# A change to a kernel

A Trainium2 kernel in raw Bass. Each change is traced through the code before it is run; then its result is given, and at the end why.

## The inputs

From the reference program:

~~~python
D_MODEL = 1024
BATCH = 1
SEQ = 256
DEPTH = 2
DEC_BATCH = 8
DEC_SEQ = 4
PAST_LEN = 2048
PAGE_SIZE = 128
D_MIX = D_MODEL
GROUP_W = D_MIX // 4
H_A = 4
HD_A = GROUP_W // H_A
CONV_W = 4
LRU_C = 8.0
H_B = 4
DK_B = GROUP_W // H_B
DV_B = GROUP_W // H_B
H_C = 4
DK_C = GROUP_W // H_C
DV_C = GROUP_W // H_C
H_D = 4
DK_D = GROUP_W // H_D
DV_D = GROUP_W // H_D
CHUNK = 64
ROPE_BASE = 10000.0
D_FF = 2816
N_EXPERTS = 8
TOP_K = 2
D_FF_EXPERT = 1408
N_DENSE = (DEPTH + 1) // 2
N_MOE = DEPTH // 2
ALPHA = (2.0 * DEPTH) ** 0.25
BETA = (8.0 * DEPTH) ** -0.25
LN_EPS = 1e-5
HEAD_EPS = 1e-6
NEG_BIG = -1e30
LB_FLOOR = 1e-30
PROJ_SIZES = (GROUP_W, GROUP_W,
              H_B * DK_B, H_B * DK_B, H_B * DV_B, H_B * DV_B, H_B, H_B,
              H_C * DK_C, H_C * DK_C, H_C * DV_C, H_C * DV_C,
              H_D * DK_D, H_D * DK_D, H_D * DV_D, H_D * DV_D)
D_IN = sum(PROJ_SIZES)
kernel_name = 'hybrid_rglru_mlstm_retnet_hgrn2_decode_step'
~~~

The reference program's inputs, by name, type and shape:

~~~text
x_prompt: float32 [1, 256, 1024]
x_sample: float32 [8, 4, 1024]
state_rglru_h: float32 [2, 8, 256]
state_rglru_conv: float32 [2, 8, 3, 256]
state_mlstm_C: float32 [2, 8, 4, 64, 64]
state_mlstm_n: float32 [2, 8, 4, 64]
state_mlstm_m: float32 [2, 8, 4]
state_ret_S: float32 [2, 8, 4, 64, 64]
state_hgrn_S: float32 [2, 8, 4, 64, 64]
w_in: float32 [2, 1024, 3592]
w_out: float32 [2, 1024, 1024]
ln_mix_g: float32 [2, 1024]
ln_mix_b: float32 [2, 1024]
ln_ffn_g: float32 [2, 1024]
ln_ffn_b: float32 [2, 1024]
conv_w: float32 [2, 4, 256]
conv_b: float32 [2, 256]
lru_wr: float32 [2, 4, 64, 64]
lru_br: float32 [2, 256]
lru_wi: float32 [2, 4, 64, 64]
lru_bi: float32 [2, 256]
lru_lambda: float32 [2, 256]
mlstm_bi: float32 [2, 4]
mlstm_bf: float32 [2, 4]
mlstm_norm_g: float32 [2, 256]
ret_norm_g: float32 [2, 256]
hgrn_lb: float32 [2, 256]
hgrn_norm_g: float32 [2, 256]
ffn_w1: float32 [1, 1024, 2816]
ffn_w3: float32 [1, 1024, 2816]
ffn_w2: float32 [1, 2816, 1024]
moe_router: float32 [1, 1024, 8]
moe_router_b: float32 [1, 8]
moe_w1: float32 [1, 8, 1024, 1408]
moe_w3: float32 [1, 8, 1024, 1408]
moe_w2: float32 [1, 8, 1408, 1024]
~~~

## The kernel

This version passes the check below. Parts that the changes do not touch are left out, as marked.

~~~python
from contextlib import ExitStack
import numpy as np
import concourse.bass as bass
from concourse import mybir
F32 = mybir.dt.float32
U32 = mybir.dt.uint32
ALU = mybir.AluOpType
ACT = mybir.ActivationFunctionType
AX_X = mybir.AxisListType.X
P = 128
D, KT = 1024, 8
SEQ, NB, DSEQ = 256, 8, 4
NS = NB * DSEQ
T = SEQ + NS
DEPTH, GW, NH, HD = 2, 256, 4, 64
# ... lines 16 to 18 left out
NPT = 28
XA, GA, QB, KB, VB, OB, QC, KC, VC, GC, QD, FD, ID, GD = range(0, NPT, 2)
# ... lines 21 to 27 left out
WS = SEQ + P + NS
LEVELS = (64, 32, 16, 8, 4, 2, 1)
NEG = -1e30
# ... lines 31 to 35 left out
SEVEN_GROUPS = ((0, 2), (2, 5), (5, 7))
CAP, NG, GT = 96, 3, 32
HALVES = slice(0, P), slice(P, T)
TH = T // 2
# ... lines 40 to 42 left out
NUP, KH, KD = 11, KT // 2, 11
HALF_OUT, HALF_DOWN = 6, 5
NCH = 4
CH, CO = D_FE // NCH, D // NCH
FT = D_FE // P
SLOT_AT = (((6, 0), (7, 0), (6, T)), ((6, P), (7, P), (7, T)), ((6, SEQ), (7, SEQ), (6, T + P)))
# ... lines 49 to 62 left out
for _name, _n in (("vectors", NVEC), ("state_cols", 160), ("gate_bias", 2 * DEPTH), ("m0", DEPTH * NB),
                  ("router", KT * HR), ("router_bias", NE)):
    COLS[_name] = (sum(n for _, n in COLS.values()), _n)
# ... lines 66 to 72 stand in the diff
x_sum ln_mean_ps ln_sq ln_fold ln_var_ps ln_xc ln_sd ln_xn z_xc dve_chain
y_stored lgp_ps lgp_done logits_ps first_xe xtk_ps xtk_done flag_ready lg_ready xg_zeroed small_zeroed sel_done pos_ps count_ps places_done oh_ready oh_ps
# ... lines 75 to 78 left out
STEPS = {
    "gate_ps": "gates gif mcol mb",
    "gate_dv": "gsb lif abs rows mcol",
    "gate_ac": "exp ln rows mb",
    "lru_ps": "gates",
    "lru_dv": "conv decay om out gelu",
    "lru_ac": "tanh decay sqrt",
    "hg_ps": "L0 L1 L2 L3 L4 L5 L6 L7 L7s vt keys c0 c1 out states var rb",
# ... lines 87 to 93 stand in the diff
    "ml_dv": "qs w01 w23 keys y pstate states ctr vs rr n",
    "ml_ac": "e01 e23 vt sq sd",
    "th_ac": "ga2 ga GD GC OB",
    "mixed": "A D C B",
# ... lines 98 to 112 left out
def shape_tables():
    parts, where, at = [], {}, 0
    def put(name, a):
        nonlocal at
        a = np.asarray(a, np.float32)
        full = np.zeros((P,) + a.shape[1:], np.float32)
        full[:a.shape[0]] = a
        flat = full.reshape(P, -1)
        where[name] = (at, a.shape[0], a.shape[1:])
        parts.append(flat)
        at += flat.shape[1]
    r = np.arange(P)
    put("ident", np.eye(P))
    put("iota8", np.ones((P, 1)) * np.arange(NE)[None])
    put("groupsum", (r[:, None] % HR == np.arange(NE)[None]))
    put("slot0", np.ones((P, 1)) * (CAP * np.arange(NE))[None])
    put("ones", np.ones((P, P)))
    put("lnmean", np.full((P, P), 1.0 / D))
# ... lines 131 to 137 stand in the diff
    rows = r % HD % half
    put("cos", np.cos(ang.astype(np.float64))[rows])
    put("sin", np.sin(ang.astype(np.float64))[rows] * np.where(r % HD < half, -1.0, 1.0)[:, None])
    j = r[:, None]
    i_seq = np.arange(SEQ)[None]
# ... lines 143 to 149 stand in the diff
    w = np.zeros((P, 3, NH))
    w[:, 0] = np.exp(lg[None] * (SEQ - 1 - j))
    w[:, 1] = np.exp(lg[None] * (P - 1 - j))
    w[:, 2] = np.exp(lg[None] * (DSEQ - 1 - j % DSEQ))
    put("retkeyw", w * HD ** -0.5)
# ... lines 155 to 160 left out
        same = j // (2 * s) == r[None] // (2 * s)
# ... lines 162 to 172 left out
def decoder_kernel(nc, A, out, tab, where):
    with ExitStack() as ctx:
        def sb(name, shape):
            return ctx.enter_context(nc.sbuf_tensor(name, shape, F32))
        S = {n: ctx.enter_context(nc.semaphore(n)) for n in SEMAPHORES}
# ... lines 178 to 187 left out
        def ev(tile, l):
            panel = ORDER.index(tile - tile % 2)
            if panel in SEVEN:
                return seven_out(l, panel - SEVEN.start, 1)
            return S["in_ev"], N_IN * l + dense(2 * panel + tile % 2) + 1
# ... lines 193 to 210 left out
        UP = sb("up_slots", [P, 11, 2048])
        OV = sb("overlay", [P, 11264])
        TB = sb("tables", [P, tab.shape[1]])
# ... lines 214 to 220 stand in the diff
        SM = sb("small", [P, 600])
        LC = sb("layer_consts", [P, 16])
        PS = ctx.enter_context(nc.psum_tensor("ps", [P, 8, 512], F32))
        def tb(name):
            at, rows, shape = where[name]
            n = int(np.prod(shape))
            a = TB[0:rows, at:at + n]
            if len(shape) == 2:
                a = a.rearrange("p (a b) -> p a b", a=shape[0])
            return a
        def cut(buf, at, *shape):
            a = buf[:, at:at + int(np.prod(shape))]
            if len(shape) == 2:
                a = a.rearrange("p (a b) -> p a b", a=shape[0])
            if len(shape) == 3:
                a = a.rearrange("p (a b c) -> p a b c", a=shape[0], b=shape[1])
            if len(shape) == 4:
                a = a.rearrange("p (a b c d) -> p a b c d", a=shape[0], b=shape[1], c=shape[2])
            return a
# ... lines 240 to 243 left out
        ident = tb("ident")
        onesc = tb("ones")
        proj = cut(OV, 0, NPT, T)
        mixed = cut(OV, NPT * T, KT, T)
        ROWS = OV[:, (NPT + KT) * T:11264]
        hid = cut(OV, 0, 22, T)
        SQS = [cut(OV, at * T, KT, T) for at in (0, NPT, 0)]
        XS, RSTD, SDEV = (cut(OV, at * T, 1, T)[:, 0] for at in (25, 26, 27))
        scr = UP[:, 6:11, :].rearrange("p a b -> p (a b)")
        XB = [cut(scr, 4410 + 576 * i, 2, T) for i in range(2)]
# ... lines 254 to 263 stand in the diff
        UPW = UPF[:, 0:16 * D_FE].rearrange("p (s n) -> p s n", n=D_FE)
        W1_PAIR = [UPW[:, W1_AT[k]:W1_AT[k] + 2] for k in range(0, KT, 2)]
# ... lines 266 to 293 left out
        UPSUM = [[cut(UPF, 8 * 2048 + 3072 * h + 1024 * i, 2, KH, P) for i in range(3)] for h in range(2)]
        UPB = [UP[:, s:s + 2, :].rearrange("p j (k n) -> p j k n", n=256) for s, _ in UP_SLOTS]
# ... lines 296 to 302 stand in the diff
        DNSUM = cut(UPF, 8 * 2048 - 192 - 3 * KD * P, 3, KD, P)
        WD = [cut(UPF, 2048 * s[0], 2 * KD, 256) for s in DOWN_SLOTS]
        TX = cut(UPF, 3584, 4, KH, TH)
        BLOCKS = [[cut(UPF, at + 512 * j, KH, P) for j in range(7)] for at in SEVEN_AT]
        SEVEN_OUT = [cut(UPF, at, n, TH) for at, n in ((9472, 2), (9760, 3), (6 * 2048 + 9530, 2))]
# ... lines 308 to 310 left out
        PFIN = sb("prompt_states", [P, 3, 2, HD])
        QH = sb("sample_queries", [P, 2, 2, NS])
        GE = sb("end_decay", [P, 2, 1 + NB])
        SC0 = sb("chunk_state", [P, 2, HD])
        N0S = sb("tmp_small", [P, 64])
        rli, rlf, rtmp = ROWS[:, 0:T], ROWS[:, T:2 * T], ROWS[:, 2 * T:3 * T]
        risc = ROWS[:, 3 * T:3 * T + NS]
        rb, rm = SM[:, 0:T], SM[:, T:2 * T]
# ... lines 319 to 325 stand in the diff
        QN, IS = proj[:, GD, 0:2 * NS].rearrange("p (w t) -> p w t", w=2), sb("inter_scale", [P, 2, NS])[:, :, :]
        k_hg, q_hg, b_hg = proj[:, FD:FD + 2], mixed[:, 6:8], proj[:, GA:GA + 2]
        ATALL = mixed[:, 2:6].rearrange("p k t -> p (k t)")
        AT = ATALL[:, 0:2 * NH * P].rearrange("p (c h i) -> p c h i", c=2, h=NH)
        ATs = ATALL[0:NS, 2 * NH * P:2 * NH * P + NH * NS].rearrange("p (h i) -> p h i", h=NH)
# ... lines 331 to 349 left out
        YG = nc.dram_tensor("expert_rows", (NE * CAP, D), F32, kind="Internal").ap()
        block = ctx.enter_context(nc.Block())
# ... lines 352 to 354 left out
            return b[:, :, :, 0], b[:, :, :, 1]
        def right(x, e):
# ... lines 357 to 362 stand in the diff
        def _(sp):
            def x_half_in(i):
                k = slice(4 * i, 4 * i + 4)
# ... lines 366 to 374 left out
            for l in range(DEPTH):
# ... lines 376 to 380 left out
                if l:
                    sp.wait_ge(S["up_ps"], 11)
# ... lines 383 to 387 left out
                for i in range(SEVEN.start):
                    if i >= 2:
                        sp.wait_ge(S["in_ps"], N_IN * l + 2 * i - 2)
# ... lines 391 to 402 left out
                    if i == 3:
                        if l:
                            sp.wait_ge(S["down_ps"], 3)
                        seven_in(0)
                sp.wait_ge(S["in_ps"], N_IN * l + 2 * SEVEN.start)
                seven_in(1)
                for q in range(2, N_SEVEN):
                    sp.wait_ge(*seven_group("sx_pe", l, q - 2, 2))
                    seven_in(q)
                    if q == 4:
                        sp.wait_ge(*mark("ml_ps", "states", l))
                        refill(5, ("out", l, 3), w_out[l][3])
                sp.wait_ge(*seven_group("sx_pe", l, N_SEVEN - 2, 2))
                refill(3, ("in", l, len(ORDER) - 1), w_in[l][len(ORDER) - 1])
                sp.wait_ge(*seven_group("sx_pe", l, N_SEVEN - 1, 2))
# ... lines 418 to 422 left out
                sp.wait_ge(S["in_ps"], N_IN * (l + 1))
# ... lines 424 to 426 left out
                if l == 0:
                    for n in range(1, NUP):
                        if n == 1:
                            sp.wait_ge(*mark("mixed", "B", 0))
                        elif n == 2:
                            sp.wait_ge(S["out_ps"], 2)
                        elif n > 2:
                            sp.wait_ge(S["up_ps"], n - 2 if n < 8 else n - 1)
                        for j, (s, w) in enumerate(zip(UP_SLOTS[n], (f_w1, f_w3))):
                            refill(s, ("up", n, j), w[0][n])
                        if n == 7:
                            sp.wait_ge(S["up_ps"], 6)
                            down_in(0)
                    sp.wait_ge(S["up_ps"], NUP)
                    down_in(1)
                    for m in range(2, 4):
                        sp.wait_ge(S["down_ps"], m - 1)
                        down_in(m)
            w1, w3, w2 = (A[n][0] for n in ("moe_w1", "moe_w3", "moe_w2"))
            def up_weights(pairs, sems, w, e, step):
                rows = w[e].rearrange("(p k) n -> p k n", k=KT)
                for i in range(KT // 2):
                    sp.wait_ge(step, KT * (e - 1) + 2 * i + 2)
                    sp.dma_start(pairs[i], rows[:, 2 * i:2 * i + 2, :]).then_inc(sems[i], 16)
            def last_down_weights():
                rows = w2[NE - 1].rearrange("(p i) d -> p i d", i=FT)
# ... lines 453 to 455 left out
                sp.dma_start(wide[:, 0:3], rows[:, 0:3, :]).then_inc(w2_last[0], 16)
                sp.wait_ge(S["u1_step"], KT * NE - 1)
                sp.dma_start(wide[:, 3:6], rows[:, 3:6, :]).then_inc(w2_last[1], 16)
                sp.wait_ge(S["u1_step"], KT * NE)
                sp.dma_start(wide[:, 6:8], rows[:, 6:8, :]).then_inc(w2_last[2], 16)
                sp.dma_start(pair, rows[:, 9:FT, :]).then_inc(w2_last[3], 16)
                sp.wait_ge(S["dn_step"], FT * (NE - 1))
                sp.dma_start(W2ALL[:, 7:8, :], rows[:, 8:9, :]).then_inc(w2_last[2], 16)
            def down_weights(e):
                rows = w2[e].rearrange("(p i) d -> p i d", i=FT)
                for j, (i, end) in enumerate(W2_PARTS):
                    sp.wait_ge(S["dn_step"], FT * (e - 1) + end)
                    sp.dma_start(W2ALL[:, i:end, :], rows[:, i:end, :]).then_inc(w2_full[j], 16)
            def first_pair(pairs, sems, w, i):
                rows = w[0].rearrange("(p k) n -> p k n", k=KT)
                sp.dma_start(pairs[i], rows[:, 2 * i:2 * i + 2, :]).then_inc(sems[i], 16)
# ... lines 472 to 474 left out
            sp.wait_ge(S["in_ps"], 2 * N_IN)
            first_pair(W1_PAIR, w1_full, w1, 0)
            sp.wait_ge(*mark("mixed", "B", 1))
            for i in range(1, 4):
                first_pair(W1_PAIR, w1_full, w1, i)
            sp.wait_ge(S["out_ps"], HALF_OUT + 1)
            first_pair(W3_PAIR, w3_full, w3, 0)
            sp.wait_ge(S["out_ps"], HALF_OUT + 2)
            first_pair(W3_PAIR, w3_full, w3, 1)
            first_down_part(1)
            sp.wait_ge(S["out_ps"], HALF_OUT + 5)
            first_pair(W3_PAIR, w3_full, w3, 2)
            sp.wait_ge(S["out_ps"], HALF_OUT + 6)
            first_pair(W3_PAIR, w3_full, w3, 3)
            first_down_part(3)
            sp.wait_ge(S["x_ready"], 6 * KT)
# ... lines 491 to 513 left out
        def _(pool):
# ... lines 515 to 531 left out
            for l in range(DEPTH):
# ... lines 533 to 537 left out
                if l:
                    pool.wait_ge(S["states_stored"], 16 * STORES * l)
                for kind in range(3):
                    pool.dma_start(S0[:, kind], A["states"][l, kind]).then_inc(S["s0_in"], 16)
                if l:
                    pool.wait_ge(S["out_ps"], 1)
                    for n in range(2):
                        for i in range(4):
# ... lines 546 to 553 stand in the diff
                values(VM_ML, 0)
                if l == 0:
                    for e in range(NE):
                        pool.dma_start(XG[CAP * e:CAP * e + CAP, :], tab[0:CAP, 0:D]).then_inc(S["xg_zeroed"], 16)
                pool.wait_ge(*mark("lru_dv", "out", l))
                pool.wait_ge(*mark("hg_ac", "vt", l))
                values(VM_HG, 2)
                pool.wait_ge(*mark("ret_ac", "vt", l))
                pool.wait_ge(*mark("ml_dv", "rr", l))
                values(VM_RET, 1)
                def store(dst, src, **kw):
                    pool.dma_start(dst, src, **kw).then_inc(S["states_stored"], 16)
# ... lines 566 to 568 left out
                pool.wait_ge(*mark("ml_dv", "states", l))
                store_states(0)
                store(out["mlstm_m"][l], M1[0:P:HR, :])
                pool.wait_ge(*mark("hg_dv", "states", l))
# ... lines 573 to 575 left out
                pool.wait_ge(*mark("ret_dv", "states", l))
# ... lines 577 to 599 left out
            for i, name in enumerate(("ln_ffn_g", "ln_ffn_b")):
                pool.dma_start(LNROWS[:, i], A[name][1:2, :].to_broadcast([P, D])).then_inc(S["ln_rows_in"], 16)
# ... lines 602 to 613 left out
            pool.wait_ge(S["states_stored"], 16 * DEPTH * STORES)
        @block.tensor
        def _(pe):
            def mm(o, lhsT, rhs, start=True, stop=True):
                return pe.matmul(o, lhsT, rhs, start=start, stop=stop)
# ... lines 619 to 623 left out
            def mean(q, h, evicted, count):
# ... lines 625 to 631 left out
                mm(PS[:, 6, c], tb("lnmean"), X[:, 7, c], False, True).then_inc(S["ln_mean_ps"], 1)
# ... lines 633 to 645 left out
            def x_half(q, h, k):
                pe.wait_ge(S["x_ready"], 2 * KT * q + KT * h + k + 1)
            def mix(l):
                A_, B_, C_ = 2, 4, 6
                def need(name, step):
                    pe.wait_ge(*mark(name, step, l))
                def end(ins, name, step):
                    done(ins, name, step, l)
                def proj_tile(i, *cols):
# ... lines 655 to 658 left out
                    if i // 2 > SEVEN.start:
                        pe.wait_ge(*seven_group("sx_ac", l, N_SEVEN - 1, 1 + i % 2))
                    elif i >= 2:
                        pe.wait_ge(S["in_ev"], N_IN * l + i - 1)
# ... lines 663 to 665 left out
                    if cols[-1].stop == T:
                        last.then_inc(S["in_ps"], 1)
                def seven(q, start, end):
# ... lines 669 to 672 left out
                    for j in range(start, end):
                        g = 0 if j < 2 else 1 if j < 5 else 2
                        at = j - SEVEN_GROUPS[g][0]
# ... lines 676 to 678 left out
                        if at == 0:
                            if 3 * q + g >= 2:
                                pe.wait_ge(S["sx_ac"], 3 * N_SEVEN * l + 3 * q + g - 1)
                            else:
                                pe.wait_ge(S["in_ev"], N_IN * l + dense(2 * SEVEN.start - 2 + 3 * q + g) + 1)
                        if j == 2:
                            pe.wait_ge(S["sx_t"], 4 * l + 4)
# ... lines 686 to 696 left out
                        if j + 1 == SEVEN_GROUPS[g][1]:
                            last.then_inc(S["sx_pe"], 1)
                def rows_of(h):
                    return HD * (h % 2), h // 2
                def tokens(t):
                    return P if t < 2 else NS
# ... lines 703 to 721 left out
                def gate_heads():
                    need("hg_dv", "m0")
                    for n in range(NH):
                        r, p = rows_of(n)
                        last = mm(PS[r:r + HD, A_ + p, 0:NS], head_row(n, HD), risc[HR * n:HR * n + HR])
                    end(last, "gate_ps", "mb")
                def head_row(n, width):
                    c = HR * n
                    return ident[c:c + HR, c:c + 1].to_broadcast([HR, width])
# ... lines 731 to 738 stand in the diff
                        mm(o[:, P:SEQ], sel, row[:, P:SEQ], False, False)
                    for o, sel, row in heads:
# ... lines 741 to 751 left out
                def values(bank, kind, tile, name):
                    pe.wait_ge(*ev(tile + 1, l))
# ... lines 754 to 766 left out
                def keys(bank, src, name):
# ... lines 768 to 795 left out
                def carried(o, p, carry, q):
                    for b in range(NB):
                        c = slice(DSEQ * b, DSEQ * b + DSEQ)
                        for h in range(2):
                            r = slice(HD * h, HD * h + HD)
                            last = mm(o[h][:, SEQ + DSEQ * b:SEQ + DSEQ * b + DSEQ], carry(r, p, b), q[r, p, c],
# ... lines 802 to 808 stand in the diff
                    return lambda r, p, b: s0(kind)[r, p, b, :]
                def prompt_state(o, rhs, buf, p, h):
                    mm(o, key(buf, 0, 2 * p + h), rhs(0, 2 * p + h), True, False)
                    return mm(o, key(buf, 1, 2 * p + h), rhs(1, 2 * p + h), False, True)
                def sample_states(bank, buf, vm, nth, name, pairs=(0, 1)):
                    if 0 in pairs:
                        pe.wait_ge(S["vm_ready"], 3 * l + nth)
# ... lines 816 to 842 left out
                def level_sample(bank):
                    for p in range(2):
                        for h in range(2):
# ... lines 846 to 856 stand in the diff
                    end(last, name, "mean")
                def head_var(bank, sq, name):
                    for n in range(NH):
# ... lines 860 to 867 left out
                if l == 0:
# ... lines 869 to 873 left out
                    for h, sem in enumerate((S["first_panel_in"], full[0])):
# ... lines 875 to 882 left out
                        for b in range(2):
# ... lines 884 to 888 left out
                            if h:
                                last.then_inc(S["in_ps"], 1)
                else:
# ... lines 892 to 903 left out
                    tile_out(3, lambda k: slot(1)[:, k, 0:P], KT, X, c=second).then_inc(S["in_ps"], 1)
# ... lines 905 to 925 left out
                pe.wait_ge(*ev(QB + 1, l))
# ... lines 927 to 957 left out
                for p in range(2):
                    if p:
# ... lines 960 to 967 stand in the diff
                sample_states(B_, 0, VM_ML, 1, "ml_ps", (1,))
                seven(3, 2, 3)
                need("hg_dv", "m6")
# ... lines 971 to 980 stand in the diff
                seven(4, 2, 5)
                need("ret_dv", "rot_k")
# ... lines 983 to 988 stand in the diff
                seven(5, 0, 2)
                need("hg_ac", "vt")
                need("hg_dv", "hk")
                keys(B_, XB[1], "hg_ps")
# ... lines 993 to 1059 left out
            for l in range(DEPTH):
                mix(l)
                pe.wait_ge(S["in_ev"], N_IN * (l + 1))
                first, second = LN_HALVES[2 * l]
                out = S["out_x"], HALF_OUT * l
                def out_tile(u, b, c, bank):
                    for n, k in enumerate((0, 1, 6, 7, 4, 5, 2, 3)):
                        last = mm(PS[:, bank + b, c], slot(2 + u)[:, k, b * P:b * P + P], mixed[:, k, c], n == 0, n == KT - 1)
                    if b:
                        last.then_inc(S["out_ps"], 1)
                pe.wait_ge(full[2], loaded["out", l, 0])
                for part in ((0, 1, 6, 7, 4, 5), (2, 3)):
                    for b in range(2):
                        for n, k in enumerate(part):
                            if b == 0 and n % 2 == 0:
                                pe.wait_ge(S["mixed"], 4 * l + (n // 2 + 1 if len(part) > 2 else 4))
                            last = mm(PS[:, b, 0:T], slot(2)[:, k, b * P:b * P + P], mixed[:, k], k == 0, k == 3)
                last.then_inc(S["out_ps"], 1)
# ... lines 1078 to 1350 left out
            def last_slots():
                pe.wait_ge(S["gh_ready"], 1)
                for t in range(3):
                    n = P if t < 2 else NS
                    for g in range(NG):
                        bank, at = SLOT_AT[t][g]
# ... lines 1357 to 1434 left out
            with pe.Else():
# ... lines 1436 to 1452 left out
                for e in range(NE):
                    if e:
                        pe.wait_ge(S["moe_h"], FT * e)
                    mm(PS[:, 0, 0:T], ident[0:NE, e:e + 1].to_broadcast([NE, P]), GROW).then_inc(S["d_gate_ps"], 1)
# ... lines 1457 to 1491 left out
        def _(act):
            def f(o, i, fn, **kw):
                return act.activation(o, i, fn, **kw)
# ... lines 1495 to 1509 left out
            def shift_tiles(q, l, h, b, tiles):
                c = LN_HALVES[q][h]
                for k in tiles:
                    act.wait_ge(S["ln_xn"], 2 * KT * q + KT * h + k + 1)
                    f(X[:, k, c], X[:, k, c], ACT.Identity, bias=vec[b][:, KT * l + k:KT * l + k + 1]
                      ).then_inc(S["x_ready"], 1)
# ... lines 1516 to 1518 left out
            def mix(l):
                def need(name, step):
                    act.wait_ge(*mark(name, step, l))
                def end(ins, name, step):
                    done(ins, name, step, l)
                def tile(i):
                    n = ORDER[i // 2] + i % 2
                    act.wait_ge(S["in_ps"], N_IN * l + dense(i) + 1)
                    f(proj[:, n], PS[:, 3 if l and i == 2 else i % 2, 0:T], ACT.Copy).then_inc(S["in_ev"], 1)
                def seven(q, g):
                    act.wait_ge(*seven_group("sx_pe", l, q, g))
# ... lines 1530 to 1532 left out
                    f(SEVEN_OUT[g], PS[:, (3 * q + g) % 2, 0:n * TH].rearrange("p (n t) -> p n t", n=n), ACT.Copy
                      ).then_inc(S["sx_ac"], 1)
# ... lines 1535 to 1539 left out
                def decays(bank, h0, step):
                    need("ml_ps", step)
                    for h in (h0, h0 + 1):
                        o = PS[:, bank + h - h0]
                        f(E[:, h, 0:SEQ], o[:, 0:SEQ], ACT.Exp, bias=mcol[:, 0, 0, h:h + 1])
                        f(E[:, h, SEQ:SEQ + P], o[:, SEQ:SEQ + P], ACT.Exp, bias=mcol[:, 1, 0, h:h + 1])
                        last = f(E[0:NS, h, SEQ + P:WS], o[0:NS, SEQ + P:WS], ACT.Exp, bias=mcol[0:NS, 2, 0, h:h + 1])
# ... lines 1547 to 1555 stand in the diff
                tile(0)
                need("gate_dv", "abs")
                end(f(rtmp, rtmp, ACT.Exp, scale=-1.0), "gate_ac", "exp")
# ... lines 1559 to 1563 left out
                act.wait_ge(*ev(QD + 1, l))
# ... lines 1565 to 1608 left out
                end(f(h_[:, :, 0:WC], r_[:, :, 0:WC], ACT.Tanh), "lru_ac", "decay")
                seven(2, 1)
# ... lines 1611 to 1616 stand in the diff
                f(XB[1], XB[1], ACT.Exp)
                f(GE[:, :, 0:1], b_hg[:, :, SEQ - 1:SEQ], ACT.Exp)
# ... lines 1619 to 1635 left out
                act.wait_ge(*ev(GA + 1, l))
# ... lines 1637 to 1648 left out
                act.wait_ge(*ev(GD + 1, l))
# ... lines 1650 to 1653 left out
                act.wait_ge(*ev(GC + 1, l))
# ... lines 1655 to 1658 left out
                act.wait_ge(*ev(OB + 1, l))
# ... lines 1660 to 1671 left out
            for l in range(DEPTH):
# ... lines 1673 to 1681 left out
                else:
# ... lines 1683 to 1687 left out
                    act.wait_ge(S["states_stored"], 16 * STORES * DEPTH)
# ... lines 1689 to 1741 left out
            with act.If(sparse):
# ... lines 1743 to 1746 left out
                def rows_out(e):
# ... lines 1748 to 1750 left out
                    for g in range(NG):
                        f(YB[:, g], PS[:, (0 if e == NE - 2 else 3 * ((e + 1) % 2)) + g, 0:CO], ACT.Copy).then_inc(S["y_ev"], 1)
                    act.wait_ge(S["y_ev"], NG * (e + 1))
                    dst = YG[CAP * e:CAP * e + CAP, :].rearrange("(g t) (c n) -> c t g n", g=NG, c=NCH)
                    for c in range(NCH):
                        act.dma_start(dst[c], YB[GT * c:GT * c + GT, :, :]).then_inc(S["y_sent"], 16)
# ... lines 1757 to 1776 left out
        def _(v):
# ... lines 1778 to 1785 left out
            tt, ts, stt, cp = v.tensor_tensor, v.tensor_scalar, v.scalar_tensor_tensor, v.tensor_copy
# ... lines 1787 to 1843 left out
            def center(q, h):
# ... lines 1845 to 1847 left out
                for i in range(2):
                    x4 = X[:, 4 * i:4 * i + 4, c]
                    tt(x4, x4, PS[:, 6, c].unsqueeze(1).to_broadcast([P, 4, n]), SU).then_inc(S["ln_xc"], 1)
# ... lines 1851 to 1868 left out
            def mix(l):
                def need(name, step):
                    v.wait_ge(*mark(name, step, l))
                def end(ins, name, step):
                    done(ins, name, step, l)
# ... lines 1874 to 1904 left out
                def gate_cols():
                    need("gate_ps", "mcol")
                    cp(mcol[:, 0:2], PS[:, 6, 0:16].rearrange("p (t k h) -> p t k h", t=2, k=2))
                    end_wait(cp(mcol[0:NS, 2], PS[0:NS, 6, 16:24].rearrange("p (k h) -> p k h", k=2)), "gate_dv", "mcol")
                def conv():
                    v.wait_ge(*ev(XA + 1, l))
# ... lines 1911 to 1942 left out
                def lru_scan():
                    need("lru_ac", "sqrt")
                    link(tt(ig, ig, om, M))
                    starts = slice(SC, WC, 3 + DSEQ)
                    h0 = STC[:, 96 + 16 * l:112 + 16 * l].rearrange("p (b w) -> p w b", b=NB)
                    link(tt(tmp, a[:, :, starts], h0, M))
                    link(tt(ig[:, :, starts], ig[:, :, starts], tmp, AD))
                    link(v.memset(a[:, :, starts], 0.0))
                    for p in range(2):
                        last = v.tensor_tensor_scan(hh[:, p], a[:, p], ig[:, p], 0.0, M, AD)
                    link(last)
                    cp(mixed[:, 0:2, 0:SEQ], hh[:, :, 0:SEQ])
                    cp(mixed[:, 0:2, SEQ:T].rearrange("p a (b t) -> p a b t", b=NB),
                       h_[:, :, SC:WP].rearrange("p a (b s) -> p a b s", b=NB)[:, :, :, 0:DSEQ])
                    cp(OUTC[:, 54:56], hh[:, :, SEQ - 1])
                    end(cp(OUTC[:, 56:72].rearrange("p (b w) -> p w b", b=NB), hh[:, :, SC + DSEQ - 1:WC:3 + DSEQ]),
                        "lru_dv", "out")
# ... lines 1960 to 1965 left out
                def gelu_out():
                    need("th_ac", "ga")
# ... lines 1968 to 1978 stand in the diff
                    need(name.replace("_dv", "_ps"), "s" + step[1:])
                    w, ws = WT[:, 2 * p:2 * p + 2, 0:SEQ + P], WT[0:NS, 2 * p:2 * p + 2, SEQ + P:WS]
                    sc, scs = PS[:, bank:bank + 2, 0:SEQ + P], PS[0:NS, bank:bank + 2, SEQ + P:WS]
# ... lines 1982 to 1990 left out
                def keys(bank, buf, name):
                    need(name.replace("_dv", "_ps"), "keys")
                    for t in range(3):
                        n = P if t < 2 else NS
                        dst = KTK[0:n, buf, t, :].rearrange("p (h d) -> p h d", h=NH)
# ... lines 1996 to 2018 left out
                def mlstm_spread():
                    need("ml_ps", "var")
# ... lines 2021 to 2028 stand in the diff
                    for p in range(2):
                        last = tt(s0(0)[:, p], s0(0)[:, p], cs[:, p].unsqueeze(2).to_broadcast([P, NB, HD]), M)
                    link(last)
                    end(tt(OUTC[:, 74:90].rearrange("p (b w) -> p w b", b=NB), tmp,
# ... lines 2033 to 2039 left out
                def forget():
                    v.wait_ge(*ev(FD + 1, l))
# ... lines 2042 to 2075 left out
                def merge(e, bank):
# ... lines 2077 to 2082 left out
                    for odd in range(2):
                        dst = ATALL[:, 0:2 * NH * P].rearrange("p (c o i) -> p c o i", o=2, i=P)[:, :, odd]
# ... lines 2085 to 2115 left out
                def token_sums():
                    if l:
                        v.wait_ge(S["x_ready"], 4 * KT)
# ... lines 2119 to 2121 left out
                    v.wait_ge(S["in_ps"], N_IN * l + 8)
# ... lines 2123 to 2125 left out
                    tt(TX[:, 2], b12, b22, SU).then_inc(S["sx_t"], 1)
                    tt(TX[:, 3], TX[:, 1], b21, SU).then_inc(S["sx_t"], 1)
                def panel_sums(q, steps=(0, 1, 2, 3)):
                    w11, w12, w22, w21, s2, s4, s1 = BLOCKS[q % 2]
                    if 0 in steps:
                        v.wait_ge(S[f"sx_in_{q % 2}"], loaded["seven", l, q])
                        tt(s1, w21, w22, AD).then_inc(S["sx_w"], 1)
                        v.wait_ge(*seven_sum(l, q, 0))
                    if 1 in steps:
                        tt(s2, s1, w11, AD).then_inc(S["sx_w"], 1)
                    if 2 in steps:
                        tt(w21, w21, w11, AD).then_inc(S["sx_w"], 1)
                    if 3 in steps:
                        v.wait_ge(*seven_sum(l, q, 1))
                        tt(s4, s2, w12, AD).then_inc(S["sx_w"], 1)
                (p1, p2), (p4, p5, p6), (p7, p3) = ([a[:, i] for i in range(a.shape[1])] for a in SEVEN_OUT)
                def first_outputs(q):
                    tile = ORDER[SEVEN.start + q]
                    v.wait_ge(*seven_group("sx_ac", l, q, 1))
                    tt(proj[:, tile, 0:TH], p1, p2, AD)
                    sig(tt(p6, p6, p1, SU), *seven_out(l, q, 0))
                def last_outputs(q):
                    tile = ORDER[SEVEN.start + q]
                    v.wait_ge(*seven_group("sx_ac", l, q, 2))
# ... lines 2150 to 2157 left out
                if l:
                    v.wait_ge(S["states_stored"], 16 * STORES * l)
# ... lines 2160 to 2166 left out
                gate_bias()
                if l == 0:
# ... lines 2169 to 2174 stand in the diff
                boundary(1)
                gate_rows()
# ... lines 2177 to 2190 left out
                v.wait_ge(*ev(QB + 1, l))
# ... lines 2192 to 2221 left out
                panel_sums(4, (2, 3))
                merge(7, 2)
                need("hg_ac", "ends")
                tt(XB[0], XB[0], q_, M)
# ... lines 2226 to 2234 stand in the diff
                weights(6, 1, "ret_dv", "w23")
                panel_sums(5)
                need("hg_ps", "keys")
                cp(KTK[:, 0, 0:2, :], PS[:, 4, :].rearrange("p (t c) -> p t c", t=2))
                end(cp(KTK[0:NS, 0, 2, :], PS[0:NS, 5, 0:256]), "hg_dv", "keys")
                keys(2, 1, "ret_dv")
# ... lines 2241 to 2243 left out
                end_wait(cp(SC0[:, :, :], PS[:, 4, 0:P].rearrange("p (a v) -> p a v", a=2)), "hg_dv", "c0")
# ... lines 2245 to 2295 left out
            def down_weight_sum(m, i):
# ... lines 2297 to 2299 left out
                if i == 0:
                    if m == 0:
                        v.wait_ge(S["up_ps"], NUP - 1)
# ... lines 2303 to 2331 left out
            def hidden_sums(g):
# ... lines 2333 to 2337 left out
                v.wait_ge(S["ffn_h"], k + n)
# ... lines 2339 to 2343 left out
            for l in range(DEPTH):
                mix(l)
                everything, (first, second) = slice(0, T), LN_HALVES[2 * l]
                def out_part(nth, u, c, bank):
                    v.wait_ge(S["out_ps"], HALF_OUT * l + nth)
                    residual(u, c, bank, S["out_x"])
                    if u < 3:
                        tile_sum(u, c, (S["out_x"], HALF_OUT * l + nth))
# ... lines 2352 to 2355 left out
                v.wait_ge(S["out_x"], HALF_OUT * l + 4)
# ... lines 2357 to 2359 left out
                if l == 0:
                    scale(0, 0, 0, "ln_mix_g")
                    out_part(6, 3, second, 2)
                    v.wait_ge(S["out_x"], HALF_OUT)
# ... lines 2364 to 2369 left out
                    v.wait_ge(S["x_ready"], KT + KH)
# ... lines 2371 to 2470 left out
                    tile_sum(0, everything, (S["down_x"], 1))
                    down_panel(1, 1, 5, 4)
                    tile_sum(1, everything, (S["down_x"], 2))
                    down_panel(2, 2, 0, 3)
                    tile_sum(2, first, (S["down_x"], 3))
                    tile_sum(2, second, (S["down_x"], 3))
# ... lines 2477 to 2554 left out
            with v.If(sparse):
                def tokens(e):
                    v.wait_ge(S[f"xgt_in_{e % 2}"], 64 * ((e + 1) // 2))
                    if e >= 2:
                        v.wait_ge(S["u3_step"], KT * (e - 1))
                    for g in range(NG):
                        last = v.transpose(XE[e % 2][:, :, GT * g:GT * g + GT],
                                           XGT[e % 2][:, g].rearrange("p (n k) -> p k n", k=KT))
                    last.then_inc(S["xe_done"], 1)
# ... lines 2564 to 2586 left out
                for e in range(NE):
# ... lines 2588 to 2592 left out
                    else:
# ... lines 2594 to 2601 left out
                        for t in range(3):
                            bank, at = SLOT_AT[t][2]
# ... lines 2604 to 2716 left out
def _results(r):
    c = r["columns"].transpose(0, 2, 1)
    def rows(at, shape):
# ... lines 2720 to 2725 left out
    both = []
# ... lines 2727 to 2732 left out
def kernel(**inputs):
# ... lines 2734 to 2740 left out
    tables, where = shape_tables()
# ... lines 2742 to 2747 left out
~~~

## The check

Each version is built for the chip and then run in the instruction-level simulator with its race detector on. The run must end, and the outputs must be finite and agree with the reference within bounds. A version can fail by a data race, a semaphore race, a deadlock, NaN or inf, wrong values, a read of memory that it has not written, or a refusal by the build. The simulator fills memory that was never written with NaN and refuses most reads of bytes that still belong to an earlier tile. The race detector takes semaphore waits and drains, with what follows from them, as order. Queue order serves between TensorE's matmuls and transposes, except in the row-tile case below; on another engine it does not order a compute instruction's write after an earlier compute instruction's read, whatever the distance. It also counts as data races, when nothing orders them, two engines on one PSUM bank and 32-partition quadrant, reads included; two matmuls from different row tiles of one tiling mode into one bank and quadrant; and two Pool instructions in which different Q7 cores both read or both write the same 16 partitions, the cores being counted from each operand's start partition. A wait on an engine's compute instruction covers its earlier compute instructions. Most reads of SBUF or PSUM bytes last written under another tensor's name are refused, padding included.

## Change 1, to the kernel above

~~~diff
--- before.py
+++ after.py
@@ -66,7 +66,7 @@
 NCOL = sum(n for _, n in COLS.values())
 SEMAPHORES = """
 early_tables_in tables_in columns_in x_in_0 x_in_1 first_panel_in spin_ready gate_weights_in levels_zeroed lru_in s0_in prep prep_exp
-in_ps in_ev sx_in_0 sx_in_1 sx_t sx_w sx_pe sx_ac sx_dv out_ps out_x up_ps ffn_h down_ps down_x x_ready mixed vm_ready states_stored
+in_ps in_ev sx_in_0 sx_in_1 sx_t sx_w sx_pe sx_ac sx_dv swap_in out_ps out_x up_ps ffn_h down_ps down_x x_ready mixed vm_ready states_stored
 w_sums dw_sums x_sums h_sums ffn_pe ffn_dv ffn_ac
 gate_ps gate_dv gate_ac lru_ps lru_dv lru_ac hg_ps hg_dv hg_ac ret_ps ret_dv ret_ac ml_ps ml_dv ml_ac
 th_ac
@@ -87,7 +87,7 @@
     "hg_dv": "kneg kb q x0 x1 l0 x2 l1 m0 x3 l2 m1 x4 l3 m2 m3 x5 l4 m4 x6 l5 m5 l6 m6 ends m7 hk m7s "
              "keys c0 c1 y states rr n",
     "hg_ac": "kexp qtanh ln z0 z1 z2 z3 z4 z5 z6 ends vt sq sd",
-    "ret_ps": "swap_k swap_q s01 s23 keys vt out pstate states mean var rb",
+    "ret_ps": "s01 s23 keys vt out pstate states mean var rb",
     "ret_dv": "rot_k rot_q qs w01 w23 keys y pstate states ctr rr n",
     "ret_ac": "vt sq sd",
     "ml_ps": "ma01 ma23 s01 s23 vt keys out pstate states mean var rb",
@@ -131,7 +131,7 @@
     put("before", r[:, None] < r[None])
     put("headmean", (r[:, None] // HD == r[None] // HD) / HD)
     half = HD // 2
-    put("swap", r[:, None] == (r[None] // HD) * HD + (r[None] % HD + half) % HD)
+    put("room", np.zeros((P, P)))
     pos = np.concatenate([np.arange(SEQ), PAST + np.tile(np.arange(DSEQ), NB)]).astype(np.float32)
     inv = (np.float32(10000.0) ** (-np.arange(half, dtype=np.float32) / np.float32(half))).astype(np.float32)
     ang = (pos[None, :] * inv[:, None]).astype(np.float32)
@@ -143,7 +143,11 @@
     s_i = np.arange(NS)[None]
     sample_ok = (j < NS) & (j // DSEQ == s_i // DSEQ) & (j <= s_i)
     dist = np.concatenate([i_seq - j, np.arange(P)[None] - j, np.where(sample_ok, s_i - j, -1)], 1)
-    put("causal", np.where(dist >= 0, 0.0, NEG))
+    put("causal", np.where(j >= r[None], 0.0, NEG))
+    ok = np.zeros((P, P), bool)
+    ok[:NS] = sample_ok.T
+    put("causal_sample", np.where(ok | (j >= NS), 0.0, NEG))
+    put("causal_room", np.zeros((P, WS - 2 * P)))
     lg = np.log1p(-(2.0 ** (-5.0 - np.arange(NH))))
     decay = np.exp(lg[None, :, None] * np.maximum(dist, 0)[:, None, :]) * (dist >= 0)[:, None, :]
     put("retdecay", decay * HD ** -0.5)
@@ -214,7 +218,7 @@
         X = sb("x", [P, KT, T])[:, :, :]
         CO_ = sb("columns", [P, NCOL])
         OUTC = sb("out_cols", [P, 96])
-        MB = sb("mix_or_moe", [P, 8576])
+        MB = sb("mix_or_moe", [P, 8588])
         WG = sb("gate_weights", [P, KT, HR])
         LW = sb("lru_weights", [P, 2, 2, P])
         M1 = sb("mlstm_m_new", [P, 1 + NB])
@@ -254,10 +258,11 @@
         LVL = [cut(scr, 5562 + 576 * i, 2, T) for i in range(4)]
         E = cut(scr, 7866, NH, WS)
         lg_hg = cut(scr, 9530, 2, T)
-        VT = cut(MB, 0, 3, 6 * P)
-        KTK = cut(MB, 2304, 2, 3, 2 * P)
-        S0 = cut(MB, 3840, 3, 2 * NB * HD)
-        WT = cut(MB, 6912, NH, WS)
+        VT = cut(MB, 0, 3, 6 * P + NH)
+        KTK = cut(MB, 2316, 2, 3, 2 * P)
+        S0 = cut(MB, 3852, 3, 2 * NB * HD)
+        WT = cut(MB, 6924, NH, WS)
+        VALUES_AT = ((0, HD + 1), (NH * (HD + 1), HD), (NH * (HD + 1) + 2 * P, HD))
         UPF = UP[:, :, :].rearrange("p a b -> p (a b)")
         W1 = [UPF[:, D_FE * i:D_FE * (i + 1)] for i in W1_AT]
         W3 = [UPF[:, D_FE * i:D_FE * (i + 1)] for i in W3_AT]
@@ -296,7 +301,7 @@
         S1B = [cut(UPF, 5 * 2048 + 2 * TH * i, 2, TH) for i in range(2)]
         S5B = cut(UPF, 5 * 2048 + 4 * TH, 2, TH)
         CB = cut(UPF, 5 * 2048 + 6 * TH, 2, 3, TH)
-        TD = [cut(MB, 0, KD, TH), cut(MB, KD * TH, KD, TH), None, cut(MB, 6912, KD, TH)]
+        TD = [cut(MB, 0, KD, TH), cut(MB, KD * TH, KD, TH), None, cut(MB, 6924, KD, TH)]
         T3D = [cut(MB, 2 * KD * TH, 2, TH), cut(MB, 2 * KD * TH + 2 * TH, 2, TH)]
         T3D += [cut(OV, (NPT + KT) * T + 2 * TH * i, 2, TH) for i in range(3)] + [cut(OV, 22 * T + 3 * TH, 1, TH)]
         S1D, U2D, U3D = (OV[:, 22 * T + TH * i:22 * T + TH * i + TH] for i in range(3))
@@ -319,7 +324,7 @@
         gsb = cut(scr, 5562 + 3 * 576, 1, T)[:, 0]
         mcol = SM[:, 2 * T:2 * T + 24].rearrange("p (t k h) -> p t k h", t=3, k=2)
         xpad, xc_, r_, ig_, a_, h_, om_ = (cut(scr, 630 * i, 2, WP) for i in range(7))
-        rotmp = cut(MB, 6912, 2, T), cut(MB, 6912 + 576, 2, T)
+        rotmp = cut(MB, 6924, 2, T), cut(MB, 6924 + 576, 2, T)
         VM = [UP[0:NS, 5, :], scr[0:NS, 0:2048], scr[0:NS, 2048:4096]]
         VM = [x.rearrange("p (h b v) -> p h b v", h=NH, b=NB) for x in VM]
         VM_ML, VM_HG, VM_RET = VM
@@ -357,6 +362,9 @@
             return x.rearrange("p (n h s) -> p n h s", h=2, s=LEVELS[e])[:, :, 1]
         def right_only(x, e):
             return x.rearrange("p (n s) -> p n s", s=LEVELS[e])
+        def values_of(kind, rows, t):
+            at, step = VALUES_AT[kind]
+            return VT[rows, t, at:at + NH * step].rearrange("p (h v) -> p h v", v=step)[:, :, 0:HD]
         def s0(kind):
             return S0[:, kind].rearrange("p (a b v) -> p a b v", a=2, b=NB)
         @block.sync
@@ -546,8 +554,7 @@
                             weight_sum(n, i)
                 def values(vm, kind):
                     pool.tensor_tensor(
-                        vm, VT[0:NS, 2, kind * 256:kind * 256 + 256].rearrange("p (h v) -> p h v", h=NH)
-                        .unsqueeze(2).to_broadcast([NS, NH, NB, HD]),
+                        vm, values_of(kind, slice(0, NS), 2).unsqueeze(2).to_broadcast([NS, NH, NB, HD]),
                         tb("batchmask").unsqueeze(1).unsqueeze(3).to_broadcast([NS, NH, NB, HD]),
                         ALU.mult).then_inc(S["vm_ready"], 1)
                 pool.wait_ge(*mark("ml_ac", "vt", l))
@@ -731,8 +738,9 @@
                 def decays(bank, h0, step):
                     heads = [(PS[:, bank + i], head_row(h0 + i, P), rb[HR * (h0 + i):HR * (h0 + i) + HR]) for i in range(2)]
                     for o, sel, row in heads:
-                        mm(o[:, 0:P], ident, tb("causal")[:, 0:P], True, False)
-                        mm(o[:, SEQ:WS], ident, tb("causal")[:, SEQ:WS], False, False)
+                        pe.matmul(o[:, 0:P], tb("causal"), ident, start=True, stop=False, is_transpose=True)
+                        pe.matmul(o[:, SEQ:SEQ + P], tb("causal"), ident, start=False, stop=False, is_transpose=True)
+                        pe.matmul(o[:, SEQ + P:WS], tb("causal_sample")[0:NS], ident[0:NS, 0:NS], start=False, stop=False, is_transpose=True)
                     for o, sel, row in heads:
                         mm(o[:, 0:P], sel, row[:, 0:P], False, False)
                     for o, sel, row in heads:
@@ -802,7 +810,10 @@
                                       False, b == NB - 1)
                     return last
                 def value(kind):
-                    return lambda t, h: VT[0:tokens(t), t, kind * 256 + h * HD:kind * 256 + h * HD + HD]
+                    at, step = VALUES_AT[kind]
+                    return lambda t, h: VT[0:tokens(t), t, at + h * step:at + h * step + HD]
+                def value_and_one(t, h):
+                    return VT[:, t, h * (HD + 1):(h + 1) * (HD + 1)]
                 def key(buf, t, h):
                     return KTK[0:tokens(t), buf, t, h * HD:h * HD + HD]
                 def state(kind):
@@ -846,11 +857,6 @@
                             r = slice(HD * h, HD * h + HD)
                             last = mm(PS[0:NS, bank + h, p * NS:p * NS + NS], k_hg[r, p, SEQ:T], q_hg[r, p, SEQ:T])
                     end(last, "hg_ps", "L7s")
-                def swap(bank, tile, name):
-                    pe.wait_ge(*ev(tile + 1, l))
-                    for p in range(2):
-                        last = mm(PS[:, bank + p, 0:T], tb("swap"), proj[:, tile + p])
-                    end(last, "ret_ps", name)
                 def head_mean(bank, y, name):
                     for p in range(2):
                         last = mm(PS[:, bank + p, 0:T], tb("headmean"), y[:, p])
@@ -960,8 +966,7 @@
                         seven(3, 1, 2)
                     for h in range(2):
                         r = slice(HD * h, HD * h + HD)
-                        prompt_state(PS[r, C_, p * HD:p * HD + HD], value(0), 0, p, h)
-                        prompt_state(PS[r, C_, P + p:P + p + 1], lambda t, n: onesc[:, 0:1], 0, p, h)
+                        prompt_state(PS[r, C_, p * (HD + 1):(p + 1) * (HD + 1)], value_and_one, 0, p, h)
                         last = mm(PS[r, C_, P + 8 + 8 * p:P + 16 + 8 * p], key(0, 2, 2 * p + h), tb("batchmask"))
                 end(last, "ml_ps", "pstate")
                 sample_states(B_, 0, VM_ML, 1, "ml_ps", (0,))
@@ -971,10 +976,7 @@
                 level(7, A_)
                 need("ml_dv", "states")
                 level_sample(C_)
-                swap(B_, KC, "swap_k")
                 seven(3, 3, 7)
-                need("hg_dv", "m7")
-                swap(A_, QC, "swap_q")
                 seven(4, 0, 2)
                 need("hg_dv", "m7s")
                 head_mean(C_, Y_ML, "ml_ps")
@@ -983,6 +985,7 @@
                 values(B_, 2, ID, "hg_ps")
                 seven(4, 5, 7)
                 need("ret_dv", "rot_q")
+                need("hg_dv", "m7")
                 scores(A_, QC, KC, 0, "ret_ps", "s01")
                 need("ml_dv", "ctr")
                 scores(C_, QC, KC, 1, "ret_ps", "s23")
@@ -1547,9 +1550,11 @@
                     end(last, "ml_ac", "e" + step[2:])
                 def values(bank, kind, name):
                     need(name.replace("_ac", "_ps"), "vt")
-                    c = slice(kind * 256, kind * 256 + 256)
-                    f(VT[:, 0:2, c], PS[:, bank, :].rearrange("p (t n) -> p t n", t=2), ACT.Copy)
-                    end(f(VT[0:NS, 2, c], PS[0:NS, bank + 1, 0:256], ACT.Copy), name, "vt")
+                    at, step = VALUES_AT[kind]
+                    dst = VT[:, 0:2, at:at + NH * step].rearrange("p t (h v) -> p t h v", v=step)[:, :, :, 0:HD]
+                    f(dst, PS[:, bank, :].rearrange("p (t h v) -> p t h v", t=2, h=NH), ACT.Copy)
+                    end(f(values_of(kind, slice(0, NS), 2), PS[0:NS, bank + 1, 0:256].rearrange("p (h v) -> p h v", h=NH),
+                          ACT.Copy), name, "vt")
                 def head_dev(bank, sd, name):
                     need(name.replace("_ac", "_ps"), "var")
                     end(f(sd, PS[:, bank, 0:T], ACT.Sqrt, bias=HEAD_EPS), name, "sd")
@@ -1611,6 +1616,13 @@
                 seven(2, 2)
                 need("lru_dv", "om")
                 end(f(om_[:, :, 0:WC], om_[:, :, 0:WC], ACT.Sqrt, scale=-1.0), "lru_ac", "sqrt")
+                need("ml_ps", "out")
+                for i, tile_at in enumerate((KC, QC)):
+                    act.wait_ge(*ev(tile_at + 1, l))
+                    for block in range(0, P, HD // 2):
+                        other = block ^ HD // 2
+                        act.dma_start(rotmp[i][block:block + HD // 2], proj[other:other + HD // 2, tile_at:tile_at + 2]
+                                      ).then_inc(S["swap_in"], 16)
                 seven(3, 0)
                 need("hg_dv", "ends")
                 f(XB[0], b_hg, ACT.Exp)
@@ -1968,11 +1980,11 @@
                     link(ts(GELU, GELU, 0.5, 0.5, M, AD))
                     link(tt(GELU, GELU, ga, M))
                     end(tt(mixed[:, 0:2], mixed[:, 0:2], GELU, M), "mixed", "A")
-                def rotate(bank, tile, step):
-                    need("ret_ps", "swap_" + step[4:])
-                    x, tmp2 = proj[:, tile:tile + 2], rotmp[step == "rot_q"]
+                def rotate(i, tile, step):
+                    x, tmp2 = proj[:, tile:tile + 2], rotmp[i]
+                    v.wait_ge(S["swap_in"], 128 * l + 64 * i + 64)
                     sin, cos = (tb(n).unsqueeze(1).to_broadcast([P, 2, T]) for n in ("sin", "cos"))
-                    tt(tmp2, PS[:, bank:bank + 2, 0:T], sin, M)
+                    tt(tmp2, tmp2, sin, M)
                     link(tt(x, x, cos, M))
                     end_wait(tt(x, x, tmp2, AD), "ret_dv", step)
                 def weights(bank, p, name, step):
@@ -2021,8 +2033,9 @@
                     end(stt(SD_ML, rlf, HEAD_EPS, PS[:, 6, 0:T], M, AD), "ml_dv", "vs")
                 def mlstm_states():
                     need("ml_ps", "pstate")
-                    cp(PFIN[:, 0], PS[:, 6, 0:P].rearrange("p (a v) -> p a v", a=2))
-                    cp(OUTC[:, 72:74], PS[:, 6, P:P + 2])
+                    sums = PS[:, 6, 0:2 * HD + 2].rearrange("p (a v) -> p a v", a=2)
+                    cp(PFIN[:, 0], sums[:, :, 0:HD])
+                    cp(OUTC[:, 72:74], sums[:, :, HD])
                     cs = IS[:, :, DSEQ - 1:NS:DSEQ]
                     n0 = STC[:, 128 + 16 * l:144 + 16 * l].rearrange("p (b w) -> p w b", b=NB)
                     tt(tmp, n0, cs, M)
@@ -2169,6 +2182,7 @@
                     decay_const()
                 forget()
                 queries()
+                v.memset(VT[:, 0:2, HD:NH * (HD + 1):HD + 1], 1.0)
                 link(v.memset(ATALL, 0.0))
                 decay_sums()
                 boundary(0)
@@ -2226,9 +2240,9 @@
                 end(tt(XB[1], XB[1], k_, M), "hg_dv", "hk")
                 lru_scan()
                 merge_sample()
-                rotate(4, KC, "rot_k")
+                rotate(0, KC, "rot_k")
                 panel_outputs(3)
-                rotate(2, QC, "rot_q")
+                rotate(1, QC, "rot_q")
                 end(tt(QH[:, 1], proj[:, QC:QC + 2, SEQ:T], tb("retinter"), M), "ret_dv", "qs")
                 center(6, Y_ML, "ml_dv")
                 weights(2, 0, "ret_dv", "w01")
~~~

### Trace

1. The hunks in diff order.
   - SEMAPHORES gains `swap_in`. `ret_ps` loses `swap_k swap_q`.
   - Table `swap` becomes `room`. `causal` is cut into `causal`, `causal_sample` and `causal_room`.
   - MB grows by 12 columns. VT, KTK, S0, WT, `TD[3]` and `rotmp` move, and `VALUES_AT` and `values_of` are new.
   - Pool's `values` reads through `values_of`.
   - PE `decays` uses three `is_transpose` matmuls for the mask.
   - PE `value` takes its offsets from `VALUES_AT`, and `value_and_one` with the `prompt_state` call changes bank 6 columns. `swap` is removed from banks 4/5 and 2/3, and `need("hg_dv", "m7")` moves.
   - ACT `values` writes VT with step 65 for kind 0. ACT issues eight DMAs into `rotmp` on `swap_in`.
   - DVE `rotate` reads `rotmp`. `mlstm_states` reads the new columns. A memset of ones into VT is added.

2. Table widths: `room` is 128 wide like `swap`. 128 + 128 + (416 − 256) = 416 equals the old `causal` width WS. Later offsets therefore do not move, and this closes.

3. MB layout: VT is 3·(768+4) = 2316, KTK 2·3·256 = 1536 up to 3852, S0 3·1024 up to 6924, WT 4·416 = 1664 up to 8588. That equals the new MB width. `rotmp` occupies 6924..7500 and 7500..8076, inside WT. `TD[0..1]` and the first two `T3D` end at 3168 + 576 = 3744, below 3852, so S0 stays clear of them. The three value kinds run 0..260, 260..516 and 516..772, which fits a row.

4. Are the mask values right? `pe.matmul(o[:, 0:P], tb("causal"), ident, ...)` gives out[m, n] = causal[n, m], which is 0 where n ≥ m. The old mask was 0 where query ≥ key, so they agree. For samples, lhsT is [32, 128], rhs is [32, 32] and the output is [128, 32]. `ok[:NS] = sample_ok.T` gives out[j, s] = sample_ok[j, s]. Partitions 32 and up get NEG as before.

5. Do the transposes leave PSUM ready for accumulation? The first has `start=True`, clearing the bank's bits on all four quadrants. The two with `start=False` meet clear bits and overwrite. The Trainium skill's PSUM page says an fp32 transpose sets the written bits, and that the never-accumulating pair rule concerns 1- and 2-byte elements. The later `mm(o[:, 0:P], sel, ..., False, False)` therefore adds onto the mask. Columns P..SEQ have clear bits and are overwritten first, as before.

6. Who writes the ones column? `v.memset(VT[:, 0:2, HD:NH * (HD + 1):HD + 1], 1.0)` hits columns 64, 129, 194 and 259. It stands outside `if l == 0`, so layer 1 repeats it after the FFN reused those bytes as TD. ACT's copy takes `[:, :, :, 0:HD]` and skips those columns. PE reads them in `pstate`, which follows PE's dependence on later DVE steps such as the mLSTM weights; a wait on a later DVE instruction covers the memset.

7. `prompt_state` writes 65 columns at p·65, so 0..130 in total. The batch sums start at 136, so there is no overlap. `mlstm_states` reads `sums[:, :, 0:HD]` and `sums[:, :, HD]` from 0..130, with the same a/v split. For p = 1 the `start=True` clears bits only, after p = 0's group is finished. This closes.

8. Removed swaps: banks 2/3 are next written by `scores(A_, ...)`, after the moved `need("hg_dv", "m7")`. Bank 4 is next written by `values(B_, 2, ID, ...)`, with `m6` and `rot_k` waited before. Scores keep the `rot_q` wait. No bank conflict appears.

9. The new DMAs: `act.dma_start(rotmp[i][block:block + HD // 2], proj[other:other + HD // 2, tile_at:tile_at + 2])`. Blocks 0, 32, 64 and 96 read 32, 0, 96 and 64, which is the half swap. Both sides are [32, 2, 288] in SBUF with the partition in dim 0. The destination overlays WT, and `need("ml_ps", "out")` puts PE's WT reads before it; DVE's writes of WT precede those reads. The source is covered by `ev(tile_at + 1, l)`.

10. Can ACT block for ever here? It waits for `ml_ps` out and for KC and QC before `seven(3, 0)`. PE's "out" comes before `pstate`, and group (3,1) needs `sx_ac` only up to group (2,2), so "out" does not visibly need ACT's (3,0). If QC were the seven-product panel 3 the wait would cycle, but ORDER is left out, so that is not decided.

11. The counts on `swap_in`: in layer 0 the four KC DMAs add 16 each and the four QC DMAs add 16 each, 128 in all. DVE waits `128 * l + 64 * i + 64`: 64 for KC, 128 for QC. In layer 1 the targets are 192 and 256. Is 64 reached only by KC's increments? Between the two groups ACT executes only `act.wait_ge(*ev(QC + 1, l))`, which concerns the projection of QC and not any DMA's completion. All eight DMAs can be in flight together on one semaphore.

12. The Trainium skill's DMA page says completion is not FIFO per issuing engine. It also says that two DMAs in flight on one semaphore can satisfy a wait through the later one's early increments. Example: three KC DMAs finished give 48, and early increments of the fourth and of QC's DMAs together give 16, so the sum is 64 while a KC block has not landed. The wait at 64 can thus be met by different increments.

13. Does anything else hold the QC DMAs back until KC's have landed? No `act.wait_ge(S["swap_in"], ...)` stands between the groups, and DVE signals nothing about `swap_in` to ACT there. The wait for 128 is sound, being the full count; layer 1's DMAs come after PE work that follows `rot_q`, so layers do not mix. The hole is the first wait in each layer.

14. Consequence: `tt(tmp2, tmp2, sin, M)` could read a block still being written, and `tt(x, x, cos, M)` could overwrite KC while a DMA still reads it. Those are data races following from the same wait; the wait itself is the ambiguous object. Elsewhere some in-flight loads, or groups of loads, have their own semaphores: `sx_in_0` and `sx_in_1`, the `w1_full` list, `xgt_in_{e % 2}`.

15. Ranking: masks, layout, ones column and PSUM traffic close. The shared semaphore with an intermediate wait is present in both layers, whatever the operand timing. A deadlock through ORDER is only possible. The forecast is a semaphore race on `swap_in` at the `rot_k` wait.

Verdict before the run: it fails with a semaphore race (chance of passing: 14 in 100).

### Result

The version failed with a data race.

~~~text
PsumBankConflict: PSUM bank conflict (core 0): PE WRITE(ps) and the earlier PE WRITE(ps) both use PSUM bank 5, partitions 0-31, and nothing orders them: the earlier instruction is PE instruction #136 and engine PE is only synchronized with PE instructions through #102. PSUM collision: two Tensor Engine matmuls from different row tiles (stationary operands at SBUF partitions 0 and 32, tiling mode 32x128) write the same PSUM bank quadrant (partitions 0-127 and 0-127) without ordering. The PE array runs different row tiles of one tiling mode concurrently; on trn2 this is NRT error 1004 (PSUM_COLLISION) at 4 or more fp32 columns per matmul and silently wrong sums at 1-2 columns.
Prior Instruction I-715 :  PE Matmult out=[dt.float32@ps_set+2944:[[4096, 128], [1, 32]]] in=[dt.float32@tables_set:[[5614, 32], [1, 32]], dt.float32@tables_set+1496:[[5614, 32], [1, 128]]] start_tensor_calc=False stop_tensor_calc=False is_transpose=True tile_size=(32, 128) tile_position=(0, 0) 
Current Instruction I-717 :  PE Matmult out=[dt.float32@ps_set+2560:[[4096, 128], [1, 128]]] in=[dt.float32@small_set+19200:[[600, 32], [1, 128]], dt.float32@tables_set+179680:[[5614, 32], [0, 128]]] start_tensor_calc=False stop_tensor_calc=False tile_size=(32, 128) tile_position=(32, 0) 
~~~

## Trying a fix

The earlier write, I-715, is the sample mask of `decays`: offset 2944 is bank 5, column 384. Its slice `tb("causal_sample")[0:NS]` contracts over 32 rows, so it runs as tile (32, 128) at row 0. I-717 adds head 1's row from partition 32 (19200 = 32 * 600) into bank 5, column 0, at row tile 32. Only queue order separates them. Heads 2 and 3 repeat the slip at rows 64 and 96. The mask must contract over all 128 rows, as before; rows 32 and up of both operands add zero. A plain matmul does that and avoids a transpose with a non-square identity.

Steps 11 to 13 show a second fault: 64 on `swap_in` can be filled by QC's DMAs. `rotate` must await all eight.

~~~diff
--- before.py
+++ after.py
@@ -741,5 +741,5 @@
                         pe.matmul(o[:, 0:P], tb("causal"), ident, start=True, stop=False, is_transpose=True)
                         pe.matmul(o[:, SEQ:SEQ + P], tb("causal"), ident, start=False, stop=False, is_transpose=True)
-                        pe.matmul(o[:, SEQ + P:WS], tb("causal_sample")[0:NS], ident[0:NS, 0:NS], start=False, stop=False, is_transpose=True)
+                        mm(o[:, SEQ + P:WS], tb("causal_sample"), ident[:, 0:NS], False, False)
                     for o, sel, row in heads:
                         mm(o[:, 0:P], sel, row[:, 0:P], False, False)
@@ -1983,5 +1983,5 @@
                 def rotate(i, tile, step):
                     x, tmp2 = proj[:, tile:tile + 2], rotmp[i]
-                    v.wait_ge(S["swap_in"], 128 * l + 64 * i + 64)
+                    v.wait_ge(S["swap_in"], 128 * l + 128)
                     sin, cos = (tb(n).unsqueeze(1).to_broadcast([P, 2, T]) for n in ("sin", "cos"))
                     tt(tmp2, tmp2, sin, M)
~~~

The sample mask now runs in the full-array mode, so no two row tiles of one mode meet there, and its clear written bits make it overwrite. `swap_in` is awaited only at 128 and 256, each the full total. ACT already waits for QC before `seven(3, 0)`, so the longer first wait likely adds no cycle. The left-out ORDER and the moved layout of MB could still hide a deadlock or a race; these weigh less than the two closed faults. Chance of passing: 71 in 100.

The patched version passed the check.

The run confirms the two edits together. The row-tile fault is cured, at the price of one mask's transpose. "must contract over all 128 rows" is too strong: a wait between the two matmuls would also order them. The `swap_in` edit, not tested alone, gives up rotating KC while QC's DMAs run; a semaphore for each group would keep that. The forecast on ORDER guessed at left-out lines. The patched version was not run on a chip.

## Why change 1 failed

The deciding rule is in the check's text and on the Trainium skill's PSUM page: different row tiles of one tiling mode may run concurrently, so queue order does not serve, and disjoint columns of a bank do not help. Before the change the mask used all 128 rows of `ident`, which is no row tile of that mode. A chip would be exposed too: the page gives error 1004 at 4 or more columns, and these write 32 and 128. Whether this pair overlaps in time on a chip is not run.

The trace in hindsight. Step 4 wrote "lhsT is [32, 128], rhs is [32, 32]" and tested only the values. Step 5 tested only written bits and accumulation. Neither asked which row tile the operands select. Step 8's "No bank conflict appears" looked at banks 2, 3 and 4 for the removed swaps only.

The printed code showed it: `[0:NS]` starts at partition 0, while `ident[c:c + HR, c:c + 1]` with `c = HR * n` and `rb[HR * (h0 + i):...]` start at another partition for every head but head 0. The check's text names the row-tile exception.

Steps 11 to 13 named a second fault, the shared `swap_in` with a wait at 64. It is real: nothing orders QC's increments after the wait at 64 or after KC's increments, which that wait means to count. But the first run stopped at the bank conflict and the patched version no longer has that wait, so no run shows the checker's verdict on it. Step 15 ranked it first after counting the masks and the PSUM traffic as closed; for the sample mask that was false.

To carry over. When a change adds or alters a matmul that contracts over fewer than 128 rows, find the rows of its tiling mode and its row tile from the stationary operand's row count and its start partition. Compare them with those of every matmul into the same PSUM bank and quadrant that nothing but queue order separates: one mode with different row tiles is the fault.
